# A change to a kernel

A Trainium2 kernel in raw Bass. Each change is traced through the code before it is run; then its result is given, and at the end why.

## The inputs

From the reference program:

~~~python
D_MODEL = 1024
BATCH = 1
SEQ = 512
DEPTH = 2
DEC_BATCH = 8
DEC_SEQ = 1
PAST_LEN = 2048
PAGE_SIZE = 128
EPS = 1e-6
N_SUB = 3
MACARON_W = 0.5
D_FF = 2816
HG_HEADS = 8
HG_KEY = 128
HG_VAL = 128
HG_WIDTH = HG_HEADS * HG_VAL
HG_CHUNK = 64
SSM_HEADS = 16
SSM_HEAD_DIM = 64
SSM_INNER = SSM_HEADS * SSM_HEAD_DIM
SSM_GROUPS = 4
SSM_STATE = 128
SSM_CONV = 4
SSM_CONV_CH = SSM_INNER + 2 * SSM_GROUPS * SSM_STATE
SSM_CHUNK = 64
AB_SIZES = (HG_HEADS * HG_KEY, HG_HEADS * HG_KEY, HG_WIDTH, HG_WIDTH, SSM_INNER, SSM_CONV_CH, SSM_HEADS)
AB_IN = sum(AB_SIZES)
AB_OUT = HG_WIDTH + SSM_INNER
MLA_HEADS = 16
MLA_Q_RANK = 512
MLA_KV_RANK = 256
MLA_NOPE = 128
MLA_ROPE = 64
MLA_V = 128
MLA_SCALE = (MLA_NOPE + MLA_ROPE) ** -0.5
ROPE_THETA = 10000.0
Q_BLOCK = 128
kernel_name = "hgrn2_ssd_mla_macaron_adaln_step"
F32 = jnp.float32
~~~

The reference program's inputs, by name, type and shape:

~~~text
x_prompt: float32 [1, 512, 1024]
x_sample: float32 [8, 1, 1024]
c_prompt: float32 [1, 1024]
c_sample: float32 [8, 1024]
state_hgrn: float32 [8, 8, 128, 128]
state_ssm: float32 [8, 16, 128, 64]
state_conv: float32 [8, 3, 2048]
cache_ckv: float32 [160, 128, 256]
cache_kpe: float32 [160, 128, 64]
page_table: int32 [8, 16]
ada_w: float32 [2, 1024, 9216]
ada_b: float32 [2, 9216]
norm_pre: float32 [2, 3, 1024]
norm_post: float32 [2, 3, 1024]
ffn_wg: float32 [2, 2, 1024, 2816]
ffn_wu: float32 [2, 2, 1024, 2816]
ffn_wd: float32 [2, 2, 2816, 1024]
w_in_ab: float32 [1024, 7184]
w_out_ab: float32 [2048, 1024]
hg_lb_logits: float32 [3, 1024]
hg_norm: float32 [1024]
ssm_conv_w: float32 [4, 2048]
ssm_conv_b: float32 [2048]
ssm_dt_bias: float32 [16]
ssm_a_log: float32 [16]
ssm_d: float32 [16]
ssm_norm: float32 [1024]
mla_w_dq: float32 [1024, 512]
mla_g_q: float32 [512]
mla_w_uq: float32 [512, 3072]
mla_w_dkv: float32 [1024, 320]
mla_g_kv: float32 [256]
mla_w_uk: float32 [256, 16, 128]
mla_w_uv: float32 [256, 16, 128]
mla_w_o: float32 [2048, 1024]
~~~

## The kernel

This version passes the check below. Parts that the changes do not touch are left out, as marked.

~~~python
from contextlib import ExitStack
import numpy as np
import concourse.bass as bass
from concourse import mybir
F32 = mybir.dt.float32
F32R = mybir.dt.float32r
BF16 = mybir.dt.bfloat16
I32 = mybir.dt.int32
ALU = mybir.AluOpType
ACT = mybir.ActivationFunctionType
AX_X = mybir.AxisListType.X
P = 128
# ... lines 13 to 17 left out
HT = T // 2
# ... lines 19 to 120 left out
def build_program(nc, A, O):
    ctx = ExitStack()
    with ctx:
# ... lines 124 to 131 left out
        def sem(name):
            return ctx.enter_context(nc.semaphore(name))
# ... lines 134 to 142 left out
        R = sb("inv_rms", [P, T])
# ... lines 144 to 257 left out
        GZ = ar.take(2, T)
# ... lines 259 to 341 left out
        post_sums_ready = sem("post_sums_ready")
        post_root = sem("post_root")
        half_done = sem("half_done")
        half_taken = sem("half_taken")
        xr_ready = sem("xr_ready")
        hid_ready = sem("hid_ready")
        bf_ready = sem("bf_ready")
        rest_ready = sem("rest_ready")
        acc_ready = sem("acc_ready")
        x_ready = sem("x_ready")
        w_hi_ready = sem("w_hi_ready")
        w_bf_ready = sem("w_bf_ready")
        w_rest_ready = sem("w_rest_ready")
        part_done = sem("part_done")
        silu_ready = sem("silu_ready")
        gu_taken = sem("gu_taken")
        gu_ready = sem("gu_ready")
        oc_bf = sem("oc_bf")
        oc_hi = sem("oc_hi")
        oc_rest = sem("oc_rest")
        y_taken = sem("y_taken")
        out_stored = sem("out_stored")
        c_exp = sem("c_exp")
        vec_in = sem("vec_in")
        lb_exp = sem("lb_exp")
        h_vf = sem("h_vf")
        h_vt = sem("h_vt")
        h_exp = sem("h_exp")
        h_v = sem("h_v")
        h_f = sem("h_f")
        h_lf = sem("h_lf")
        h_d = sem("h_d")
        h_ex = sem("h_ex")
        h_qk = sem("h_qk")
        h_kd = sem("h_kd")
        h_kt = sem("h_kt")
        h_kdt = sem("h_kdt")
        h_vs = sem("h_vs")
        h_vb = sem("h_vb")
        h_vk = sem("h_vk")
        h_u = sem("h_u")
        h_s = sem("h_s")
        h_p = sem("h_p")
        h_ptk = sem("h_ptk")
        h_att = sem("h_att")
        h_o = sem("h_o")
        h_sq = sem("h_sq")
        h_ss = sem("h_ss")
        h_r = sem("h_r")
        h_done = sem("h_done")
        s_loaded = sem("s_loaded")
        s_new = sem("s_new")
        s_stored = sem("s_stored")
        g_in = sem("g_in")
        d_step = sem("d_step")
        d_act = sem("d_act")
        d_pe = sem("d_pe")
        g_raw = sem("g_raw")
# ... lines 400 to 405 stand in the diff
        g_xd = sem("g_xd")
        g_xs = sem("g_xs")
        g_bc = sem("g_bc")
        g_cb = sem("g_cb")
        g_wl = sem("g_wl")
        g_wle = sem("g_wle")
        g_seg = sem("g_seg")
        g_sege = sem("g_sege")
        g_bcx = sem("g_bcx")
        g_m = sem("g_m")
        g_xw = sem("g_xw")
        g_u = sem("g_u")
        g_s = sem("g_s")
        g_bcfree = sem("g_bcfree")
        g_xb = sem("g_xb")
        g_uu = sem("g_uu")
        g_y = sem("g_y")
        g_yv = sem("g_yv")
        g_sq = sem("g_sq")
        g_ss = sem("g_ss")
        g_r = sem("g_r")
        g_done = sem("g_done")
        st_in = sem("st_in")
        st_out = sem("st_out")
        st_ok = sem("st_ok")
        st_cin = sem("st_cin")
        st_cv = sem("st_cv")
        cv_ok = sem("cv_ok")
        m_proj = sem("m_proj")
        m_copy = sem("m_copy")
        m_ss = sem("m_ss")
        m_root = sem("m_root")
        m_norm = sem("m_norm")
        m_perm = sem("m_perm")
        m_cks = sem("m_cks")
        p_qc = sem("p_qc")
        p_perm = sem("p_perm")
        p_qp = sem("p_qp")
        p_ql = sem("p_ql")
        p_qlt = sem("p_qlt")
        p_v = sem("p_v")
        p_vc = sem("p_vc")
        p_k = sem("p_k")
        p_kc = sem("p_kc")
        p_sc = sem("p_sc")
        p_mx = sem("p_mx")
        p_pr = sem("p_pr")
        p_pn = sem("p_pn")
        p_pt = sem("p_pt")
        p_ptc = sem("p_ptc")
        p_o = sem("p_o")
        p_oc = sem("p_oc")
        k_in = [sem("k_in0"), sem("k_in1")]
        k_free = [sem("k_free0"), sem("k_free1")]
        b_q = sem("b_q")
        b_sc = sem("b_sc")
        b_mx = sem("b_mx")
        b_ex = sem("b_ex")
# ... lines 464 to 487 left out
        def pair(bank, cols=HT, rows=P):
            return PS[0:rows, bank:bank + 2, 0:cols]
        def two(ap):
            return ap.rearrange("p (a b) -> p a b", a=2)
# ... lines 492 to 506 left out
                if stage == ("up", 4):
                    GROUPS["pairs"] = (n_groups, MH // 2, 12)
                    n_groups += 3 * (MH // 2)
                if s % 3 != 1 or stage[0] == "down":
                    GROUPS[stage] = (n_groups, loads, tiles_)
                    n_groups += loads * -(-tiles_ // DC)
        FFN_OF = {0: 0, 2: 1, 3: 2, 5: 3}
        NORM_OF = {0: 0, 1: 1, 2: 2, 3: 3, 5: 4}
        def side(hf):
            return slice(hf * HT, (hf + 1) * HT)
        def prompt_half(hf):
            return slice(hf * HT, min((hf + 1) * HT, NP_))
        def piece(n, hf, c):
            return 16 * n + 8 * hf + c + 1
        def split(n, hf, c):
            return piece(NORM_OF[n], hf, c)
        def after_down(s):
            base, loads, tiles_ = GROUPS["down", s]
            return base + loads * -(-tiles_ // DC) + 2
        FORGET, QUERY, VALUE, GATE = range(4)
        HG_TILES = ((0, DC), (0, 0), (1, 0), (1, DC))
        def hgrn_group(h, c):
            return h * 4 + (GROUPS["hgrn"][0] + c)
        def ssm_group(g, c):
            return g * 6 + (GROUPS["ssm"][0] + c)
        def ssm_weights(c):
            return W[:, (LOADS["ssm"] + c // 3) % 2, c % 3 * DC * P:(c % 3 + 1) * DC * P]
        def hgrn_weights(c):
            load, first = HG_TILES[c]
            return W[:, (LOADS["hgrn"] + load) % 2, first * P:(first + DC) * P]
        def pair_group(i, jj, c):
            fixed = GROUPS["pairs"][0] + 3 * jj + c
            return i * 6 + fixed, fixed % 2
        def pair_weights(jj, c):
            return W[:, (LOADS["pairs"] + jj) % 2, QTILE[c] * P:(QTILE[c] + 4) * P]
        def per_load(stage):
            return -(-GROUPS[stage][2] // DC)
        def group(stage, i, jj, j):
            per = per_load(stage)
            fixed = GROUPS[stage][0] + jj * per + j
            return i * (2 * per) + fixed, fixed % 2
        def tiles_in(stage, j):
            return min(DC, GROUPS[stage][2] - j * DC)
        def staggered(eng, stage, cut, finish, begin=None, cut_next=None):
            loads, groups = GROUPS[stage][1], per_load(stage)
            def step(i, jj, more):
                if begin:
                    begin(i, jj)
                for j in range(2, groups):
                    cut(i, jj, j)
                for j in range(2):
                    if more:
                        cut(i, jj + 1, j)
                    elif cut_next:
                        cut_next(0, 0, j)
                finish(i, jj)
            with eng.Fori(0, loads // 2 - 1) as i:
                for jj in range(2):
                    step(i, jj, True)
# ... lines 566 to 572 stand in the diff
            sp.dma_start(X[:, :, :], A["x"]).then_inc(const_in, 16)
            sp.dma_start(CR, A["c"]).then_inc(const_in, 16)
            sp.dma_start(ADB[:, :, :], A["ada_b"]).then_inc(const_in, 16)
            sp.dma_start(NPRE[:, :, :], A["norm_pre"]).then_inc(const_in, 16)
            sp.dma_start(NPOST[:, :, :], A["norm_post"]).then_inc(const_in, 16)
            sp.dma_start(TABLE[:, :], A["page_table"]).then_inc(const_in, 16)
            def load(base, i, jj, tiles, src):
                slot = (base + jj) % 2
                sp.wait_ge(w_free, i * 2 + (base + jj + 1))
                sp.dma_start(W[:, slot, 0:tiles * P], src).then_inc(w_arrived[slot], 16)
            def ffn_up(s, f):
                base = LOADS["up", s]
                with sp.Fori(0, FC // 2) as i:
                    for jj in range(2):
                        load(base, i, jj, 2 * DC, A["ffn_gu"][i * 2 + (f * FC + jj)])
            def down(s, src, tiles, first):
                base = LOADS["down", s]
                def weights(i, jj):
                    load(base, i, jj, tiles, src[i * 2 + (first + jj)])
                def ada(i, jj):
                    if s < 5:
                        sp.wait_ge(mod_sums, i * 2 + ((s + 1) * 8 + jj + 1))
                        sp.dma_start(AD[:, :], A["ada_w"][i * 2 + ((s + 1) * 8 + jj)]).then_inc(ada_arrived, 16)
                if s == 1:
                    weights(0, 0)
                    weights(0, 1)
                    sp.wait_ge(part_done, ssm_group(SG_ - 1, 5) + 3)
                    ada(0, 0)
                else:
                    ada(0, 0)
                    weights(0, 0)
                    weights(0, 1)
                ada(0, 1)
                with sp.Fori(1, DC // 2) as i:
                    for jj in range(2):
                        weights(i, jj)
                        ada(i, jj)
            with sp.Fori(0, NMOD // 6) as i:
                for jj in range(2):
                    load(0, i, jj, 24, A["ada_w"][i * 2 + jj])
            for layer in range(2):
                ffn_up(layer * 3, layer * 2)
                down(layer * 3, A["ffn_wd"], FC, layer * 2 * DC)
                if layer == 0:
                    with sp.Fori(0, HG) as h:
                        for jj in range(2):
                            load(LOADS["hgrn"], h, jj, 16, A["w_hgrn"][h * 2 + jj])
                    with sp.Fori(0, SG_) as g:
                        for jj in range(2):
                            load(LOADS["ssm"], g, jj, 24, A["w_ssm"][g * 2 + jj])
                    down(1, A["w_out_ab"], 16, 0)
                else:
                    base = LOADS["latent"]
                    load(base, 0, 0, 16, A["mla_dq"][0])
                    load(base, 0, 1, 16, A["mla_dq"][1])
                    load(base, 0, 2, 24, A["mla_dkv"])
                    with sp.Fori(0, MH // 4) as i:
                        for jj in range(2):
                            load(LOADS["pairs"], i, jj, 24, A["mla_pairs"][i * 2 + jj])
# ... lines 632 to 661 left out
        def _(pool):
# ... lines 663 to 687 left out
            for g in range(SG_):
# ... lines 689 to 691 left out
                pool.wait_ge(g_raw, g * 4 + 4)
# ... lines 693 to 721 left out
        def _(pe):
# ... lines 723 to 937 left out
            def hgrn():
                def project(h, c, bank, between=None, late=False, ahead=0):
                    product_by_pass(hgrn_group(h, c) + 4 * ahead, bank, c % 2, DC, 0, GHH, GHB, GHL, True, True,
                                    (GWH, GWB, GWL), between, late).then_inc(part_done, 1)
                def values_and_gate(h, ahead, sums=None):
# ... lines 943 to 948 left out
                    project(h, VALUE, 2, sums, False, ahead)
                    if ahead:
                        pe.wait_ge(h_r, h + 1)
                    project(h, GATE, 4, values_by_token, True, ahead)
                def head(h, more):
# ... lines 954 to 973 left out
                    if more:
                        project(h, FORGET, 2, None, False, 1)
# ... lines 976 to 987 left out
                    if more:
                        pe.wait_ge(h_ptk, h * 8 + 10)
                        project(h, QUERY, 0, None, False, 1)
# ... lines 991 to 1003 left out
                        last = pe.matmul(PS[:, 7, b:b + 1], S0[:, b, :], QS[:, NP_ + b:NP_ + b + 1],
                                         start=True, stop=True)
                    last.then_inc(h_o, 1)
                    def sums():
                        pe.wait_ge(h_sq, h + 1)
                        product(4, [ONES], [SQO]).then_inc(h_ss, 1)
                    if more:
                        values_and_gate(h, 1, sums)
                    else:
                        sums()
                def first_projections():
                    def weights(c):
                        return GWH[:, c % 2, :], GWB[:, c % 2, :], GWL[:, c % 2, :]
                    pe.wait_ge(w_bf_ready, hgrn_group(0, FORGET) + 1)
                    pe.wait_ge(w_rest_ready, hgrn_group(0, FORGET) + 1)
                    for k in range(DC):
                        pe.wait_ge(bf_ready, split(1, 0, k))
                        pe.wait_ge(rest_ready, split(1, 0, k))
                        half_tile(2, weights(FORGET), k, 0, GHH, GHB, GHL, k == 0, k == DC - 1)
                    half_by_pass(hgrn_group(0, QUERY), 0, weights(QUERY), DC, 0, 0, (GHH, GHB, GHL), True, True,
                                 lambda: pre_sums(1, 1, range(2)), lambda: pre_sums(1, 1, range(2, 4)))
                    pre_sums(1, 1, range(4, DC))
                    keep_busy(3, 15)
                    for k in range(DC):
                        pe.wait_ge(bf_ready, split(1, 1, k))
                        pe.wait_ge(rest_ready, split(1, 1, k))
                        for c, bank in ((FORGET, 3), (QUERY, 1)):
                            last = half_tile(bank, weights(c), k, 1, GHH, GHB, GHL, k == 0, k == DC - 1)
                            if k == DC - 1:
                                last.then_inc(part_done, 1)
                first_projections()
                pe.wait_ge(vec_in, 64)
                values_and_gate(0, 0)
                with pe.Fori(0, HG - 1) as h:
                    head(h, True)
                head(HG - 1, False)
                keep_busy(2, 12)
                fence()
            def ssm():
                def project(g, c, bank, between=None):
                    product_by_pass(ssm_group(g, c), bank, c % 2, DC, 0, GHH, GHB, GHL, True, True,
                                    (GWH, GWB, GWL), between, True).then_inc(part_done, 1)
                project(0, 0, XBANK[0])
                pe.wait_ge(g_in, 80)
                product(0, [DTW[:, k, :] for k in range(DC)], rows_of(MIX_IN, DC), rows=16).then_inc(d_pe, 1)
                project(0, 1, XBANK[1])
                pe.wait_ge(d_step, 4)
                for c in range(NCH):
                    pe.transpose(PS[:, 6, c * 16:(c + 1) * 16], DT[:, c * CH:(c + 1) * CH], IDENT[0:16, 0:16])
                    pe.transpose(PS[:, 7, c * 16:(c + 1) * 16], LA[:, c * CH:(c + 1) * CH], IDENT[0:16, 0:16])
                pe.transpose(PS[0:NB, 7, NCH * 16:(NCH + 1) * 16], DT[:, NP_:T], IDENT[0:16, 0:16]).then_inc(d_pe, 1)
                pe.wait_ge(d_step, 5)
                for j in range(16):
                    last = pe.matmul(PS[:, 0, j * NB:(j + 1) * NB], SEL16[:, j * P:(j + 1) * P], L3[:, NP_:T],
                                     start=True, stop=True)
                last.then_inc(d_pe, 1)
                keep_busy(1, 12)
                fence()
                def group_of_heads(g, more):
# ... lines 1063 to 1071 stand in the diff
                        for x in range(2):
                            pe.transpose(PS[:, 4 + c // 2, (c % 2) * 256 + x * P:(c % 2) * 256 + (x + 1) * P],
                                         CV[:, x, c * CH:(c + 1) * CH], IDENT)
                        pe.transpose(PS[:, 6, c * P:(c + 1) * P], CV[:, 2, c * CH:(c + 1) * CH], IDENT)
                    for x in range(2):
# ... lines 1077 to 1083 stand in the diff
                    pe.wait_ge(g_btk, g + 1)
                    pe.wait_ge(g_x, g * 4 + 4)
                    for c in range(NCH):
# ... lines 1087 to 1094 stand in the diff
                        last = pe.matmul(PS[:, 6 + c // 2, (c % 2) * 256:(c % 2 + 1) * 256], BTK[:, c, :],
                                         XW[:, c].rearrange("p a b -> p (a b)"), start=True, stop=True)
                    last.then_inc(g_u, 1)
                    pe.wait_ge(g_bcfree, g + 1)
                    keep_busy(0, 10 if more else 28)
                    pe.wait_ge(g_xs, g + 1)
                    for b in range(NB):
                        last = pe.matmul(PS[:, b // 2, (b % 2) * 256:(b % 2 + 1) * 256],
                                         SEL[:, b * P:(b + 1) * P], X3, start=True, stop=True)
                    last.then_inc(g_xb, 1)
                    pe.wait_ge(g_m, g * 4 + 4)
                    pe.wait_ge(g_s, g + 1)
                    for j in range(GH):
                        lo = (j % 2) * HD
                        for c in range(NCH):
                            cc = slice(c * CH, (c + 1) * CH)
                            out = PS[lo:lo + HD, 6 + j // 2, cc]
                            last = pe.matmul(out, XD[:, c, j, :], SEG[:, j, cc], start=True, stop=(c == 0))
                            if c:
                                last = pe.matmul(out, SS[:, c - 1, j, :], CEX[:, j, cc], start=False, stop=True)
                    last.then_inc(g_y, 1)
                    pe.wait_ge(g_uu, g * 2 + 2)
                    for x in range(2):
                        for b in range(NB):
                            last = pe.matmul(PS[:, 1, x * NB + b:x * NB + b + 1],
                                             SM0[:, b, 2 * x:2 * x + 2, :].rearrange("p a b -> p (a b)"),
                                             CV[:, 3, NP_ + b:NP_ + b + 1], start=True, stop=True)
                    last.then_inc(g_y, 1)
                    def sums():
                        pe.wait_ge(g_sq, g + 1)
                        product(0, [ONES] * 2, rows_of(SUU, 2)).then_inc(g_ss, 1)
                    if more:
                        project(g + 1, 1, XBANK[1], sums)
                    else:
                        keep_busy(4, 16)
                        sums()
                        keep_busy(4, 10)
                with pe.Fori(0, SG_ - 1) as g:
                    group_of_heads(g, True)
                group_of_heads(SG_ - 1, False)
                fence()
            def mla():
                base = LOADS["latent"]
                queries_in = [tiles(w_ready(pe, base, 0, c // 2), c % 2 * DC, DC) for c in range(4)]
                def latent(c, hf, k):
                    return pe.matmul(PS[:, 2 * c + hf, 0:HT], queries_in[c][k], H[:, k, side(hf)],
                                     start=(k == 0), stop=(k == DC - 1))
                for k in range(DC):
                    pe.wait_ge(hid_ready, piece(4, 0, k))
                    for c in range(2):
                        latent(c, 0, k)
                for c in (2, 3):
                    for k in range(DC):
                        latent(c, 0, k)
                    pre_sums(4, 1, range(4 * c - 8, 4 * c - 4))
                keep_busy(3, 11)
                for k in range(DC):
                    pe.wait_ge(hid_ready, piece(4, 1, k))
# ... lines 1153 to 1353 left out
        def _(act):
# ... lines 1355 to 1357 left out
            def inv_rms(done, width, bank=0):
                act.activation(two(R[:, :]), pair(bank), ACT.Ln, bias=const("eps"), scale=1.0 / width)
# ... lines 1360 to 1377 left out
            def normed(n, hf, c):
# ... lines 1379 to 1389 left out
                if n == 1:
                    act.drain()
                    act.activation(GHB[:, c, side(hf)], dst[:, c, side(hf)], ACT.Copy).then_inc(bf_ready, 1)
            def cut_parts(src, hi, bf):
                act.activation(hi, src, ACT.Copy).then_inc(w_hi_ready, 1)
                act.activation(bf, src, ACT.Copy).then_inc(w_bf_ready, 1)
# ... lines 1396 to 1428 left out
            def ffn_up(s, f):
                cut, cut_next = cut_of(("up", s)), cut_of(("down", s))
                def finish(i, jj):
                    act.wait_ge(part_done, group(("up", s), i, jj, 1)[0] + 3)
                    act.activation(two(SILU[:, jj, :]), pair(4 * jj), ACT.Silu).then_inc(silu_ready, 1)
# ... lines 1434 to 1465 left out
            def down(s):
# ... lines 1467 to 1470 left out
                def finish(i, jj):
                    act.wait_ge(part_done, group(stage, i, jj, groups - 1)[0] + 3)
                    act.activation(two(Y[:, i * 2 + jj, :]), pair(2 * jj), ACT.Copy)
                    act.activation(two(SILU[:, jj, :]), pair(2 * jj), ACT.Square).then_inc(y_taken, 1)
# ... lines 1475 to 1480 left out
                def take_half(hf):
# ... lines 1482 to 1485 left out
                    act.activation(Y[:, DC - 1, side(hf)], PS[:, 2 + hf, 0:HT], ACT.Copy)
# ... lines 1487 to 1511 left out
                if mixer:
                    for c in range(2 * DC):
                        if c % DC == 0:
                            cut(0, 0, c // DC)
                        if c % 2:
                            act.activation(OCH[:, c, :], OC[:, c, :], ACT.Copy).then_inc(oc_hi, 1)
                        act.activation(OCB[:, c, :], OC[:, c, :], ACT.Copy).then_inc(oc_bf, 1)
# ... lines 1519 to 1529 left out
            def ssm_cut(g, c, ahead=0):
                if c % 3 == 0:
                    w_ready(act, LOADS["ssm"], g, 2 * ahead + c // 3)
                cut_group(ssm_group(g, c) + 6 * ahead, c % 2, ssm_weights(c), DC * P, GWH, GWB)
            def hgrn():
                cut = hgrn_cut
                def projected(h, c):
                    act.wait_ge(part_done, hgrn_group(h, c) + 3)
# ... lines 1538 to 1546 left out
                def forget_gates(h, ahead=0):
                    act.wait_ge(part_done, hgrn_group(h, FORGET) + (4 * ahead + 3))
                    act.activation(two(E2), pair(2), ACT.Sigmoid)
                    act.activation(two(E2R), pair(2), ACT.Sigmoid, scale=-1.0).then_inc(h_exp, 1)
# ... lines 1551 to 1564 left out
                def head(h, more):
                    projected(h, QUERY)
                    act.activation(two(QS), pair(0), ACT.Silu).then_inc(h_exp, 1)
# ... lines 1568 to 1575 left out
                    projected(h, VALUE)
                    act.activation(two(VF), pair(2), ACT.Copy).then_inc(h_vf, 1)
                    if more:
                        cut(h, FORGET, 1)
                    else:
                        ssm_cut(0, 0)
                    act.wait_ge(h_vt, h + 1)
                    act.activation(VS, PS[0:NB, 3, 0:P], ACT.Copy)
                    act.activation(V3[0:NB], PS[0:NB, 3, 0:P], ACT.Copy)
                    act.activation(VV.rearrange("p a b -> p (a b)"), PS[:, 2, :], ACT.Copy).then_inc(h_v, 1)
                    projected(h, GATE)
                    act.wait_ge(h_done, h + 1)
                    act.activation(two(GS), pair(4), ACT.Silu).then_inc(h_exp, 1)
                    if more:
                        act.preload_act_table_set("sigmoid_and_others")
                        cut(h, QUERY, 1)
                    else:
                        ssm_cut(0, 1)
                    act.wait_ge(h_kt, h + 1)
                    act.activation(KDT.rearrange("p a b -> p (a b)"), PS[:, 4, :], ACT.Copy).then_inc(h_kdt, 1)
                    if more:
                        forget_gates(h, 1)
                        cut(h, VALUE, 1)
                    else:
                        both_tables()
                    sample_products(h)
                    if more:
                        forget_log(h, 1)
                    act.wait_ge(h_o, h * 2 + 2)
                    act.activation(SQO[:, 0:NP_], PS[:, 6, :], ACT.Square)
                    act.activation(SQO[:, NP_:T], PS[:, 7, 0:NB], ACT.Square).then_inc(h_sq, 1)
                    if more:
                        cut(h, GATE, 1)
                    act.wait_ge(h_ss, h + 1)
                    inv_rms(h_r, P, bank=4)
                with act.Fori(0, HG - 1) as h:
                    head(h, True)
                head(HG - 1, False)
                fence()
            def ssm():
                act.wait_ge(d_step, 1)
                act.activation(DTE, DTE, ACT.Exp, scale=-1.0)
                act.activation(SMS[:, 2:3], SMS[:, 1:2], ACT.Exp).then_inc(d_act, 1)
                act.wait_ge(d_step, 2)
                act.activation(DTE, DTE, ACT.Ln).then_inc(d_act, 1)
                act.wait_ge(d_pe, 2)
                act.activation(DTT.rearrange("p a b -> p (a b)"), PS[:, 6, 0:NCH * 16], ACT.Copy)
                act.activation(BT.rearrange("p a b -> p (a b)"), PS[:, 7, 0:NCH * 16], ACT.Copy)
                act.activation(DTS, PS[0:NB, 7, NCH * 16:(NCH + 1) * 16], ACT.Copy)
                act.wait_ge(d_pe, 3)
                act.activation(EAA, PS[:, 0, 0:16 * NB], ACT.Exp)
                ssm_cut(0, 2)
                fence()
                def projected(g, c):
                    act.wait_ge(part_done, ssm_group(g, c) + 3)
                act.sem_inc(g_r, 1)
                def raw(g, c, ahead=0):
                    act.wait_ge(part_done, ssm_group(g, c) + (6 * ahead + 3))
                    act.activation(two(XR[:, c, :]), pair(XBANK[c]), ACT.Copy).then_inc(g_raw, 1)
                act.wait_ge(cv_ok, 1)
                raw(0, 0)
                def group_of_heads(g, more):
                    for c in range(1, 4):
                        raw(g, c)
                        ssm_cut(g, c + 2)
                    projected(g, 4)
                    act.activation(two(GZ[:, 0, :]), pair(ZBANK[0]), ACT.Silu).then_inc(g_z, 1)
                    for c in range(4):
                        act.wait_ge(g_conv, g * 4 + (c + 1))
# ... lines 1645 to 1659 stand in the diff
                                   ACT.Exp).then_inc(g_wle, 1)
# ... lines 1661 to 1666 stand in the diff
                    if more:
                        act.wait_ge(cv_ok, g + 2)
                        raw(g, 0, 1)
                    act.wait_ge(g_yv, g + 1)
                    for x in range(2):
                        act.activation(SUU[:, x, :], EV[:, x, :], ACT.Square)
                    act.drain().then_inc(g_sq, 1)
                    act.wait_ge(g_ss, g + 1)
                    inv_rms(g_r, 2 * P)
                with act.Fori(0, SG_ - 1) as g:
                    group_of_heads(g, True)
                group_of_heads(SG_ - 1, False)
                fence()
            def mla():
                for c in range(DC):
                    normed(4, 0, c)
                pre_squares(4, 1, range(DC))
                pre_norm(4, 1)
                for c in range(DC):
                    normed(4, 1, c)
                for c in range(4):
                    act.wait_ge(m_proj, c + 1)
                    if c % 2:
                        act.sem_inc(w_free, 1)
                    act.activation(two(CQ[:, c, :]), pair(2 * c), ACT.Copy)
                    act.activation(two(Y[:, 4 + c, :]), pair(2 * c), ACT.Square).then_inc(m_copy, 1)
                def latent(c):
                    act.wait_ge(m_proj, 5 + c)
                    act.activation(two(CKV[:, c, :]), pair(2 * c + 2), ACT.Copy)
                    act.activation(two(SQL[:, c, :]), pair(2 * c + 2), ACT.Square).then_inc(m_copy, 1)
                latent(0)
                both_tables()
                act.wait_ge(m_ss, 1)
                inv_rms(m_root, 4 * P)
                def cut(i, jj, c):
                    if c == 0:
                        w_ready(act, LOADS["pairs"], i, jj)
                    g, buf = pair_group(i, jj, c)
                    cut_group(g, buf, pair_weights(jj, c), 4 * P, GWH, GWB)
                def queries(i, jj, more):
                    n = i * 2 + jj
                    for c in range(3):
                        act.wait_ge(part_done, pair_group(i, jj, c)[0] + 3)
                        if c == 1:
                            act.wait_ge(p_qp, n + 1)
                        dst = QR if c == 1 else OC[:, i * 4 + (jj * 2 + c // 2), :]
                        act.activation(two(dst), pair(QBANK[c]), ACT.Copy).then_inc(p_qc, 1)
                        if c == 0:
                            cut(i, jj, 2)
                        elif more:
                            cut(i, jj + 1, c - 1)
                for c in range(2):
                    cut(0, 0, c)
                latent(1)
                act.wait_ge(m_norm, 1)
                for c in range(4):
                    last = act.activation(CQB[:, c, :], CQ[:, c, :], ACT.Copy)
                last.then_inc(m_copy, 1)
                act.wait_ge(m_proj, 7)
                act.sem_inc(w_free, 1)
                act.activation(two(QR), pair(6), ACT.Copy).then_inc(m_copy, 1)
# ... lines 1728 to 1736 left out
                def key_piece(i, jj, hh):
                    act.wait_ge(p_kv, i * 8 + (4 * jj + 2 * hh + 1))
                    act.activation(KN[:, hh, :], PS[:, 4, :], ACT.Copy).then_inc(p_kvc, 1)
                def value_piece(i, jj, half):
# ... lines 1741 to 1743 left out
                    act.activation(VT[jj % 2][:, 2 * half:2 * half + 2].rearrange("p a b c -> p (a b c)"), PS[:, 4, :],
                                   ACT.Copy).then_inc(p_kvc, 1)
# ... lines 1746 to 1751 left out
                def transposed(i, jj, hh):
                    act.wait_ge(p_pt, i * 4 + (jj * 2 + hh + 1))
                    for kb in range(4):
                        last = act.activation(keys_of(kb), PS[:, kb, 0:NP_ - kb * P], ACT.Copy)
                    last.then_inc(p_ptc, 1)
                def mixed(i, jj, hh):
                    act.wait_ge(p_o, i * 4 + (jj * 2 + hh + 1))
                    act.activation(OC[:, i * 4 + (jj * 2 + hh), 0:NP_], PS[:, 0, :], ACT.Copy).then_inc(p_oc, 1)
                def step(i, jj, more):
# ... lines 1761 to 1773 left out
                    act.activation(PTD.rearrange("p a b -> p (a b)"), PS[:, 5, :], ACT.Copy)
                    act.activation(PTO, PS[0:NB, 6, 0:QR_], ACT.Copy).then_inc(b_ptc, 1)
# ... lines 1776 to 1787 left out
                act.activation(CKVS.rearrange("p a b -> p (a b)"), PS[0:NB, 5, 0:RC * P], ACT.Copy)
# ... lines 1789 to 1798 left out
                for n in range(2):
                    act.activation(OC[:, 8 * n:8 * n + 8, NP_:T],
                                   PS[:, n, 0:8 * NB].rearrange("p (a b) -> p a b", a=8), ACT.Copy)
# ... lines 1802 to 1822 left out
        def _(dve):
# ... lines 1824 to 1962 left out
            def ffn_up(s, f):
                cut, cut_next = cut_of(("up", s)), cut_of(("down", s))
                def finish(i, jj):
# ... lines 1966 to 1968 left out
                    tt(two(gu), pair(4 * jj + 2), two(gu), ALU.mult).then_inc(gu_taken, 1)
# ... lines 1970 to 2052 left out
            def ssm_cut(g, c, ahead=0):
                dve.wait_ge(w_hi_ready, ssm_group(g, c) + (6 * ahead + 1))
                tt(GWL[:, c % 2, :], ssm_weights(c), GWH[:, c % 2, :].bitcast(F32), ALU.subtract)\
                    .then_inc(w_rest_ready, 1)
                if c % 3 == 2:
                    dve.drain()
                    dve.wait_ge(w_bf_ready, ssm_group(g, c) + (6 * ahead + 1))
                    dve.sem_inc(w_free, 1)
# ... lines 2061 to 2068 left out
            def hgrn():
# ... lines 2070 to 2107 left out
                def head(h, more):
# ... lines 2109 to 2153 left out
                    else:
                        ssm_cut(0, 0)
# ... lines 2156 to 2166 left out
                    else:
                        ssm_cut(0, 1)
# ... lines 2169 to 2199 left out
            def ssm():
                dve.wait_ge(g_in, 80)
                dve.wait_ge(d_pe, 1)
                ts(two(DTV), pair(0, rows=16), SMS[:, 0:1], None, ALU.add)
# ... lines 2204 to 2230 left out
                ssm_cut(0, 2)
# ... lines 2232 to 2235 left out
                def convolve(g, c, ahead=0):
                    dve.wait_ge(g_raw, g * 4 + (4 * ahead + c + 1))
# ... lines 2238 to 2259 left out
                def group_of_heads(g, more):
                    dve.tensor_copy(DSN[:, 0:2], DSK[:, g])
                    dve.tensor_copy(DSN[:, 2:4], SNW[:, g])
                    for c in range(1, 4):
                        ssm_cut(g, c + 2)
# ... lines 2265 to 2270 left out
                    for x in range(2):
                        tt(XD[:, 2 * x:2 * x + 2], PS[:, 4 + x, :].rearrange("p (a b c) -> p a b c", a=2, b=GH),
                           bcast(DTG[:, 2 * x:2 * x + 2, :], 3, HD), ALU.mult)
                    tt(XDS.rearrange("p (a b) -> p a b", a=GH), PS[0:NB, 7, 0:GH * HD].rearrange("p (a b) -> p a b", a=GH),
                       bcast(DTSG, 2, HD), ALU.mult)
                    dve.drain().then_inc(g_xd, 1)
                    if more:
                        ssm_cut(g, 0, 1)
                    dve.tensor_copy(X3[0:NB], XDS)
                    dve.drain()
                    tt(XDS, XDS, X3[0:NB], ALU.subtract)
                    dve.drain()
                    dve.tensor_copy(XM, XDS)
                    dve.drain()
                    tt(X3[64:64 + NB], XDS, XM, ALU.subtract)
                    dve.tensor_copy(X3[32:32 + NB], XM)
                    dve.drain().then_inc(g_xs, 1)
                    dve.wait_ge(g_cb, g + 1)
                    tt(CBM, PS[:, 6, :].rearrange("p (a b) -> p a b", a=NCH), bcast(const("causal"), 1, NCH), ALU.mult)
                    dve.wait_ge(g_bcx, g * 4 + 4)
                    last_b = PS[:, 0:GH, CH - 1:NP_:CH]
                    dve.tensor_copy(EL, last_b)
                    tt(WL, last_b, BTG.rearrange("p a b -> p b a"), ALU.subtract)
                    dve.drain().then_inc(g_wl, 1)
                    for j in range(GH):
                        for c in range(NCH):
                            cc = slice(c * CH, (c + 1) * CH)
                            last = ts(SEG[:, j, cc], PS[:, j, cc], BTG[:, c, j:j + 1], 0.0, ALU.subtract, ALU.min)
                        last.then_inc(g_seg, 1)
                    dve.drain().then_inc(g_bcfree, 1)
                    dve.wait_ge(g_wle, g + 1)
                    dve.wait_ge(st_ok, g + 1)
                    for c in range(NCH):
                        tt(XW[:, c], XD[:, c], bcast(WL[:, :, c], 2, HD), ALU.mult)
                    dve.drain().then_inc(g_xw, 1)
                    for j in range(GH):
                        tt(CEX[:, j, :], CEX[:, j, :], CV[:, 3, 0:NP_], ALU.mult)
                        dve.wait_ge(g_sege, g * 4 + (j + 1))
                        tt(SEG[:, j, :], SEG[:, j, :], CBM.rearrange("p a b -> p (a b)"), ALU.mult).then_inc(g_m, 1)
                    dve.wait_ge(g_u, g + 1)
                    u = [PS[:, 6 + c // 2, (c % 2) * 256:(c % 2 + 1) * 256].rearrange("p (a b) -> p a b", a=GH)
                         for c in range(NCH)]
                    dve.tensor_copy(SS[:, 0], u[0])
                    for c in range(1, NCH):
                        dve.drain()
                        tt(SS[:, c], SS[:, c - 1], bcast(EL[:, :, c], 2, HD), ALU.mult)
                        dve.drain()
                        tt(SS[:, c], SS[:, c], u[c], ALU.add)
                    dve.drain().then_inc(g_s, 1)
                    dve.wait_ge(g_xb, g + 1)
                    for b in range(NB):
                        stt(SM0[:, b].rearrange("p a b -> p (a b)"), PS[:, b // 2, (b % 2) * 256:(b % 2 + 1) * 256],
                            CV[:, 2, NP_ + b:NP_ + b + 1], SM0[:, b].rearrange("p a b -> p (a b)"), ALU.mult, ALU.add)
                    dve.drain().then_inc(g_uu, 1)
                    if more:
                        ssm_cut(g, 1, 1)
                    dve.wait_ge(g_y, g * 2 + 2)
                    for x in range(2):
                        stt(EV[:, x, 0:NP_], CV[:, x, 0:NP_], DSN[:, x:x + 1], PS[:, 6 + x, :], ALU.mult, ALU.add)
# ... lines 2330 to 2335 stand in the diff
                        ssm_cut(g, 2, 1)
                        begin(g, 1)
                    dve.wait_ge(g_r, g + 2)
                    for x in range(2):
                        stt(OC[:, g * 2 + (HG + x), :], EV[:, x, :], DSN[:, 2 + x:3 + x], R[:, :], ALU.mult, ALU.mult)
                    dve.drain().then_inc(g_done, 1)
                with dve.Fori(0, SG_ - 1) as g:
                    group_of_heads(g, True)
                group_of_heads(SG_ - 1, False)
                dve.wait_ge(st_ok, SG_ + 1)
                fence()
            def mla():
                pre_norm(4, 0)
                post_norm(3, 1)
                post_scale(4)
                pre_norm(4, 1)
                dve.wait_ge(m_root, 1)
                dve.wait_ge(m_cks, 48)
                for c in range(4):
                    stt(CQ[:, c, :], CQ[:, c, :], GQ[:, c:c + 1], R[:, :], ALU.mult, ALU.mult)
                dve.drain().then_inc(m_norm, 1)
                def rest(i, jj, c):
                    g, buf = pair_group(i, jj, c)
                    dve.wait_ge(w_hi_ready, g + 1)
                    tt(GWL[:, buf, 0:4 * P], pair_weights(jj, c), GWH[:, buf, 0:4 * P].bitcast(F32), ALU.subtract)\
                        .then_inc(w_rest_ready, 1)
                def pair_of_heads(i, jj, more):
                    n = i * 2 + jj
                    rest(i, jj, 2)
                    if more:
                        rest(i, jj + 1, 0)
                    dve.wait_ge(p_perm, n + 1)
                    rotate(QPE[:, n, :], 4).then_inc(p_qp, 1)
                    dve.drain()
                    for hh in range(2):
                        dve.tensor_copy(QPS[:, i * 4 + (jj * 2 + hh), :], QPE[hh * ROPE:(hh + 1) * ROPE, n, NP_:T])
                    if more:
                        rest(i, jj + 1, 1)
                    dve.wait_ge(p_ql, n + 1)
                    dst = QL[:, :, 2 * n:2 * n + 2, :] if isinstance(n, int) else QL[:, :, bass.ds(n * 2, 2), :]
                    dve.tensor_copy(dst.rearrange("p r h b -> p h r b"),
                                    PS[:, 1, 3 * P:3 * P + 4 * NB].rearrange("p (h r b) -> p h r b", h=2, r=RC))\
                       .then_inc(p_qlt, 1)
                    dve.sem_inc(w_free, 1)
                for c in range(4):
                    dve.tensor_copy(CQH[:, c, :], CQ[:, c, :])
                dve.drain()
                for c in range(4):
                    tt(CQL[:, c, :], CQ[:, c, :], CQH[:, c, :].bitcast(F32), ALU.subtract)
                dve.drain().then_inc(m_norm, 1)
                for c in range(2):
                    rest(0, 0, c)
                dve.wait_ge(m_root, 2)
                for c in range(RC):
                    stt(CKV[:, c, :], CKV[:, c, :], GKV[:, c:c + 1], R[:, :], ALU.mult, ALU.mult)
                dve.drain().then_inc(m_norm, 1)
                dve.wait_ge(m_perm, 1)
                rotate(KPE, 4).then_inc(m_norm, 1)
                dve.drain()
# ... lines 2395 to 2481 left out
            def rotate(dst, bank=2):
                tt(two(TMP), pair(bank), two(const("sin")), ALU.mult)
# ... lines 2484 to 2601 left out
~~~

## The check

Each version is built for the chip and then run in the instruction-level simulator with its race detector on. The run must end, and the outputs must be finite and agree with the reference within bounds. A version can fail by a data race, a semaphore race, a deadlock, NaN or inf, wrong values, a read of memory that it has not written, or a refusal by the build. The simulator fills memory that was never written with NaN and refuses most reads of bytes that still belong to an earlier tile.

## Change 1, to the kernel above

~~~diff
--- before.py
+++ after.py
@@ -400,6 +400,7 @@
         g_conv = sem("g_conv")
         g_x = sem("g_x")
         g_z = sem("g_z")
+        g_zraw = sem("g_zraw")
         g_sel = sem("g_sel")
         g_tr = sem("g_tr")
         g_btk = sem("g_btk")
@@ -566,7 +567,7 @@
             for jj in range(2):
                 step(loads // 2 - 1, jj, jj == 0)
         QBANK, QTILE = (6, 2, 0), (0, 2 * 4, 4)
-        XBANK, ZBANK = (4, 2, 0, 6), (2, 0)
+        XBANK, ZBANK = (4, 2, 0, 6), (2, 4)
         @block.sync
         def _(sp):
             sp.dma_start(CT[:, :], A["const"]).then_inc(const_in, 16)
@@ -1063,9 +1064,8 @@
                     pe.wait_ge(g_r, g + 1)
                     project(g, 2, XBANK[2])
                     project(g, 3, XBANK[3])
-                    for c in range(2):
-                        pe.wait_ge(g_raw, g * 4 + (c + 2))
-                        project(g, 4 + c, ZBANK[c])
+                    pe.wait_ge(g_raw, g * 4 + 2)
+                    project(g, 4, ZBANK[0])
                     pe.wait_ge(g_x, g * 4 + 3)
                     pe.wait_ge(g_raw, g * 4 + 4)
                     for c in range(NCH):
@@ -1077,7 +1077,7 @@
                         last = pe.transpose(PS[0:NB, 7, x * P:(x + 1) * P], CV[:, x, NP_:T], IDENT)
                     last.then_inc(g_tr, 1)
                     pe.wait_ge(g_sel, g + 1)
-                    pe.wait_ge(g_z, g * 2 + 2)
+                    pe.wait_ge(g_z, g * 2 + 1)
                     for j in range(GH):
                         last = pe.matmul(PS[:, j, :], SELG[:, j, :], L3[:, 0:NP_], start=True, stop=True)
                     last.then_inc(g_bc, 1)
@@ -1087,8 +1087,10 @@
                         cc = slice(c * CH, (c + 1) * CH)
                         last = pe.matmul(PS[:, 6, cc], CV[:, 2, cc], CV[:, 3, cc], start=True, stop=True)
                     last.then_inc(g_cb, 1)
-                    if more:
-                        pe.wait_ge(g_xd, g + 1)
+                    pe.wait_ge(g_xd, g + 1)
+                    project(g, 5, ZBANK[1])
+                    if more:
+                        pe.wait_ge(g_zraw, g + 1)
                         project(g + 1, 0, XBANK[0])
                     pe.wait_ge(g_xw, g + 1)
                     for c in range(NCH):
@@ -1645,15 +1647,11 @@
                         act.activation(CV[:, c, :], CV[:, c, :], ACT.Silu).then_inc(g_x, 1)
                     if more:
                         ssm_cut(g, 0, 1)
-                    projected(g, 5)
-                    act.activation(two(GZ[:, 1, :]), pair(ZBANK[1]), ACT.Silu).then_inc(g_z, 1)
                     act.wait_ge(g_tr, g + 1)
                     act.activation(BTK.rearrange("p a b -> p (a b)"), PS[:, 6, :], ACT.Copy).then_inc(g_btk, 1)
                     act.wait_ge(g_bc, g + 1)
                     for j in range(GH):
                         act.activation(CEX[:, j, :], PS[:, j, :], ACT.Exp).then_inc(g_bcx, 1)
-                    if more:
-                        ssm_cut(g, 1, 1)
                     act.wait_ge(g_wl, g + 1)
                     act.activation(WL.rearrange("p a b -> p (a b)"), WL.rearrange("p a b -> p (a b)"), ACT.Exp)
                     act.activation(EL.rearrange("p a b -> p (a b)"), EL.rearrange("p a b -> p (a b)"),
@@ -1661,6 +1659,12 @@
                     for j in range(GH):
                         act.wait_ge(g_seg, g * 4 + (j + 1))
                         act.activation(SEG[:, j, :], SEG[:, j, :], ACT.Exp).then_inc(g_sege, 1)
+                        if j == 1:
+                            projected(g, 5)
+                            act.activation(two(GZ[:, 1, :]), pair(ZBANK[1]), ACT.Copy).then_inc(g_zraw, 1)
+                    if more:
+                        ssm_cut(g, 1, 1)
+                    act.activation(GZ[:, 1, :], GZ[:, 1, :], ACT.Silu).then_inc(g_z, 1)
                     if more:
                         ssm_cut(g, 2, 1)
                     both_tables()
@@ -2330,6 +2334,7 @@
                         stt(EV[:, x, NP_:T], CV[:, x, NP_:T], DSN[:, x:x + 1], PS[:, 1, x * NB:(x + 1) * NB],
                             ALU.mult, ALU.add)
                     dve.drain()
+                    dve.wait_ge(g_z, g * 2 + 2)
                     tt(EV[:, 0:2, :], EV[:, 0:2, :], GZ, ALU.mult)
                     dve.drain().then_inc(g_yv, 1)
                     if more:
~~~

### Trace

1. Hunks in order.
   - `g_zraw` is a new semaphore.
   - `ZBANK` goes from (2, 0) to (2, 4), so piece 5 moves from banks 0–1 to banks 4–5.
   - PE: only piece 4 is projected early, behind `g_raw >= g*4+2`.
   - PE: the wait before the SELG matmuls drops from `g_z >= g*2+2` to `g*2+1`.
   - PE: `g_xd` is now awaited in every group, piece 5 follows, and `g_zraw >= g+1` guards piece 0 of the next group.
   - ACT: the early piece-5 Silu and the early `ssm_cut(g, 1, 1)` are removed.
   - ACT: after SEG j == 1, PSUM is copied raw into `GZ[:, 1, :]`. After the loop come `ssm_cut(g, 1, 1)` (if `more`) and an in-place Silu on `GZ[:, 1, :]`.
   - DVE: a new wait `g_z >= g*2+2` before the product with `GZ`.

2. Banks 0–3 under SELG. `PS[:, j, :]` with j = 0..3 overwrites banks 0–3. Their earlier tenants are piece 2 (XBANK[2] = 0, banks 0–1), piece 1, then piece 4 (banks 2–3). Does anything still cover the ACT reads of banks 0–1, now that the wait for `g*4+3` is gone? `raw(g, c)` brings `g_raw` to g*4+c+1, so piece 2 is read at g*4+3, and PE still runs `pe.wait_ge(g_raw, g * 4 + 4)` before the transposes. Piece 4 is read by the first Silu, which raises `g_z` to g*2+1; for g = 0, 1, 3 this is 1, 3, 7, given two increments per group. Piece 4's own bank, 2, held piece 1, and its wait is `g*4+2`, the count after `raw(g, 1)`. These banks are covered.

3. Banks 4–5. The x transposes write `PS[:, 4 + c // 2, ...]`. DVE reads `PS[:, 4 + x, :]` into `XD`, then issues `dve.drain().then_inc(g_xd, 1)`. PE waits `g_xd >= g+1` and only then writes piece 5. The same wait now runs in the last group, where DVE increments `g_xd` unconditionally. Next tenant: `project(g + 1, 0, XBANK[0])` with XBANK[0] = 4. It waits `g_zraw >= g+1`, raised by the ACT Copy that reads `pair(4)`. For g = 0 this is 1, and for g = 2 it is 3. In group 3 nobody waits on `g_zraw`, but no group follows; the XB matmuls use banks b // 2 (0..3 if NB is 8), y uses 6, 7 and 1, and `keep_busy(4, 16)`, which reuses bank 4, comes behind `g_m >= g*4+4`, which DVE raises only after the Exp on SEG[3] that ACT issues after the Copy. Meanwhile CBM reads bank 6. No collision appears.

4. Weight buffers. Piece 5 uses buffer 5 % 2 = 1, cut before `g_tr` by the loop `ssm_cut(g, c + 2)` at c = 3, with the rest from DVE. The next writer of buffer 1 is `ssm_cut(g, 1, 1)`. It used to follow the early wait `projected(g, 5)`; it now follows the relocated one at j == 1. Piece 0 of the next group uses buffer 0, cut after piece 4. `part_done` still counts 4, 5, then (g+1, 0). DVE's `ssm_cut(g, 1, 1)` waits on `w_hi_ready`, which ACT raises later but independently of DVE's position there. Buffer order holds. The body of `cut_group` is left out.

5. Is there a cycle? At j == 1 ACT waits for piece 5. PE's piece 5 waits for `g_xd`, which DVE raises before CBM and before `g_seg`. PE issues `g_cb` ahead of piece 5, so DVE can reach `g_seg`. DVE's SEG loop needs `g_bcx`, raised by ACT before its `g_wl` wait. PE's wait on `g_zraw` needs `g_seg` of g*4+2 and piece 5, both upstream. DVE's `ssm_cut(g, 0, 1)` after `g_xd` needs an ACT cut issued before the `g_tr` wait. `ssm_cut(g, 2, 1)` on ACT needs buffer 0 back from piece (g+1, 0), which depends only on `g_zraw` and weights already cut. DVE's new `g_z` wait needs the late Silu, which sits before `both_tables()` and before ACT's `g_yv` wait. No cycle closes.

6. `GZ` between engines. DVE reads all of `GZ` after `g_z >= g*2+2`; counts 2, 4, 6, 8 match two Silus per group. In the next group ACT overwrites `GZ[:, 0, :]` only after its own `act.wait_ge(g_yv, g + 1)`, raised after the DVE product and drain. `g_z` is incremented by ACT alone in order, and `g_zraw` once per group, so neither count is ambiguous.

7. `GZ` within ACT. The old code wrote `GZ[:, 1, :]` straight from PSUM in a single Silu. The new code writes it with
   `act.activation(two(GZ[:, 1, :]), pair(ZBANK[1]), ACT.Copy).then_inc(g_zraw, 1)`
   and reads it back with
   `act.activation(GZ[:, 1, :], GZ[:, 1, :], ACT.Silu).then_inc(g_z, 1)`.
   What orders the Silu's read after the Copy's write has landed? ACT never waits on `g_zraw`; the only printed waiter is PE, under `if more`. No `act.drain()` is printed between the two.

8. Could something in between serve? In the last group `more` is False, so the whole span is printed: wait `g_seg >= g*4+3`, Exp on SEG[2], wait `g_seg >= g*4+4`, Exp on SEG[3], Silu. The `g_seg` waits are raised by DVE work on SEG, which depends on banks j and `BTG`, not on the Copy. DVE can run all four SEG steps before the Copy starts, because its loop waits on nothing from ACT inside. So those waits carry no completion of the Copy. The Exps raise `g_sege`, which ACT does not await here. For g < 3, `ssm_cut(g, 1, 1)` stands in the span and its helper is left out, but the last group does not contain it.

9. Does queue order suffice? The Trainium skill's PSUM page says the ScalarE queue is strict FIFO, which is issue order. The Trainium skill's VectorE page warns that in relaxed ordering a same-engine read after a write is not safe without a semaphore; it extends that to a ScalarE accumulator output used as the next operand. It also measured that one intervening DVE op removes the stale read, so on silicon the two Exps could well hide this one. That timing observation is not an ordering edge, and the check looks for accesses that nothing orders. The kernel itself treats ACT this way: in `normed`, `act.drain()` stands between the writing of `dst` and the Copy from `dst` into `GHB` on the same engine. DVE likewise drains between dependent pairs, as around `XDS` and `X3`.

10. Other same-engine neighbours. The in-place Exp on SEG reads bytes from DVE behind `g_seg`. WL and EL come from DVE behind `g_wl`. `CV` is convolved elsewhere behind `g_conv`. None of these is an ACT result re-read by ACT. All new operands are legal: ACT reads fp32 PSUM over two banks and writes SBUF, as it does in `raw`. No tensor was added, so space is unchanged.

11. Weighing. Banks, weight buffers, counts and cross-engine waits all close. The open place is the Copy then Silu on `GZ[:, 1, :]`, with no drain and no wait carrying the Copy's completion, printed in full for the last group. Values might well come out right, since two Exps intervene, so a wrong number is less likely than a report of an unordered write and read. The forecast is a data race in SBUF on `GZ[:, 1, :]` between two ACT instructions. The remaining doubt is whether the detector counts ScalarE's own order as enough.

Verdict before the run: it fails with a data race (chance of passing: 17 in 100).

### Result

The version failed with a data race.

~~~text
RaceCondition: Single-core race (core 0)
READ(arena) without proper synchronization with prior op WRITE(arena) which is Activation instruction #638, but this READ is only synchronized with Activation instructions through #633.
Prior Instruction I-14858 : ACT Activation wait:S[part_done]>=R[Activation_tmp_14855] out=[dt.float32@arena_set+13260:[[23600, 128], [1, 520]]] in=[dt.float32@PS_set+2048:[[4096, 128], [512, 2], [1, 260]], 0, 1, 0] func=ActivationFunctionType.Copy  update:S[g_zraw]++1
Current Instruction I-14866 : ACT Activation out=[dt.float32@arena_set+13260:[[23600, 128], [1, 520]]] in=[dt.float32@arena_set+13260:[[23600, 128], [1, 520]], 0, 1, 0] func=ActivationFunctionType.Silu  update:S[g_z]++1
~~~

## Trying a fix

Step 7 found it. Copy #638 (I-14858, raising `g_zraw`) writes `GZ[:, 1, :]`; Silu I-14866 reads those 520 columns at arena offset 13260, ordered only through #633. ACT needs Copy's completion immediately before Silu; a drain there covers both values of `more`.

~~~diff
--- before.py
+++ after.py
@@ -1665,4 +1665,5 @@
                     if more:
                         ssm_cut(g, 1, 1)
+                    act.drain()
                     act.activation(GZ[:, 1, :], GZ[:, 1, :], ACT.Silu).then_inc(g_z, 1)
                     if more:
~~~

The drain completes Copy before Silu reads its output, as `normed` does between its dependent activations. It adds no semaphore count and no storage, and it waits only for earlier ACT work, so it closes no cycle. DVE still waits for both `g_z` increments before using `GZ`. The remaining risk is a second fault behind this one, perhaps in the weight-buffer order of the left-out `cut_group`; the printed waits make that unlikely. Chance of passing: 90 in 100.

The patched version passed the check.

The run confirms that ordering ACT before the late Silu is enough for the check; the patched version was not run on a chip. The drain cures the fault and keeps the whole change, but it also waits for the other earlier ACT work. The try's appeal to `normed` rests on left-out lines: only its `act.drain()` and the Copy from `dst` are printed.

## Why change 1 failed

The rule comes from the check: a read needs an ordering edge to the earlier write even on one engine. The Trainium skill's PSUM page says that a drain waits for a fully idle engine. Before the change one Silu read PSUM directly, so no read-back existed. Harm on a chip is unclear: the VectorE page measures stale same-engine reads, but one intervening DVE op removed them; here at least two Exps intervene.

The trace in hindsight. The forecast was right, by the reported cause. Steps 7 and 8 decided it. Step 8 argued from the last group because `ssm_cut` hides behind left-out helpers; the register-valued wait in the message points, likely, to a looped group, so that span gives no cover either. Step 9 leaned on left-out lines for the write of `dst` in `normed`, and step 4 on the left-out body of `cut_group`. The result settles the closing doubt: the detector does not take ScalarE's own order as enough. The patched version passes with the rest of the change in place, which supports the trace's bank, count and cycle closures in the simulator.

To carry over. When a change makes an engine read back bytes that it wrote itself, as when one ScalarE instruction is split into a copy and an in-place function, check that a drain, or a wait that carries the write's completion, stands before the read-back. A semaphore that only another engine awaits, with no signal back, does not order it, and neither do waits raised by work that does not carry the write's completion.
